# A change to a kernel

A Trainium2 kernel in Tile. Each change is traced through the code before it is run; then its result is given, and at the end why.

## The inputs

From the reference program:

~~~python
D_MODEL = 1024
BATCH = 1
SEQ = 2048
DEPTH = 1
GRID_W = 64
ATTN_HEADS = 8
HEAD_DIM = 64
ATTN_WIDTH = ATTN_HEADS * HEAD_DIM
WIN_ROWS = 8
WIN_COLS = 16
Q_COLS = 16
BAND_COLS = 2 * WIN_COLS
CONV_WIDTH = D_MODEL - ATTN_WIDTH
CONV_K = 31
IN_WIDTH = 3 * ATTN_WIDTH + 2 * CONV_WIDTH
N_EXPERTS = 16
EC_CAPACITY_FACTOR = 2
EXPERT_FF = 2048
NORM_EPS = 1e-6
kernel_name = "hybrid_natten_conformer_ec_moe_encoder"
_drawn_inputs = setup_inputs
def setup_inputs(seed: int = 0) -> dict:
    key = jax.random.key(seed)
    ks = jax.random.split(key, 20)
    f32 = jnp.float32
    nrm = lambda k, shape, scale: jax.random.normal(k, shape, f32) * scale
    gain = lambda k, shape: 1.0 + 0.02 * jax.random.normal(k, shape, f32)
    return {
        "x": jax.random.normal(ks[0], (BATCH, SEQ, D_MODEL), f32),
        "norm1_g": gain(ks[1], (DEPTH, D_MODEL)),
        "w_in": nrm(ks[2], (DEPTH, D_MODEL, IN_WIDTH), D_MODEL ** -0.5),
        "rpb": nrm(ks[3], (DEPTH, ATTN_HEADS, 2 * WIN_ROWS - 1, 2 * WIN_COLS - 1), 0.02),
        "conv_w": nrm(ks[4], (DEPTH, CONV_K, CONV_WIDTH), CONV_K ** -0.5),
        "conv_b": nrm(ks[5], (DEPTH, CONV_WIDTH), 0.02),
        "conv_ln_g": gain(ks[6], (DEPTH, CONV_WIDTH)),
        "conv_ln_b": nrm(ks[7], (DEPTH, CONV_WIDTH), 0.02),
        "attn_out_g": gain(ks[8], (DEPTH, ATTN_WIDTH)),
        "conv_out_g": gain(ks[9], (DEPTH, CONV_WIDTH)),
        "w_out": nrm(ks[10], (DEPTH, D_MODEL, D_MODEL), (2 * DEPTH * D_MODEL) ** -0.5),
        "norm2_g": gain(ks[11], (DEPTH, D_MODEL)),
        "w_router": nrm(ks[12], (DEPTH, D_MODEL, N_EXPERTS), D_MODEL ** -0.5),
        "w_gate": nrm(ks[13], (DEPTH, N_EXPERTS, D_MODEL, EXPERT_FF), D_MODEL ** -0.5),
        "w_up": nrm(ks[14], (DEPTH, N_EXPERTS, D_MODEL, EXPERT_FF), D_MODEL ** -0.5),
        "w_down": nrm(ks[15], (DEPTH, N_EXPERTS, EXPERT_FF, D_MODEL), (2 * DEPTH * EXPERT_FF) ** -0.5),
        "final_g": gain(ks[16], (D_MODEL,)),
    }
def setup_inputs(seed=0):
    import zlib
    import numpy as np
    out = dict(_drawn_inputs(seed))
    spreads = {}
    factors = {'norm1_g': 2.822,
     'rpb': 5.79,
     'conv_b': 3.305,
     'conv_ln_g': 4.918,
     'conv_ln_b': 5.644,
     'attn_out_g': 5.829,
     'conv_out_g': 5.747,
     'norm2_g': 5.831,
     'final_g': 2.859}
    for name, (base, spread) in spreads.items():
        noise = np.random.default_rng([zlib.crc32(name.encode()), seed]).standard_normal(out[name].shape)
        drawn = base * np.exp(spread * noise) if base else spread * noise
        out[name] = __import__('jax').numpy.asarray(drawn.astype(out[name].dtype))
    for name, factor in factors.items():
        out[name] = (out[name] * factor).astype(out[name].dtype)
    return out
~~~

## The kernel

This version passes the check below. Parts that the changes do not touch are left out, as marked.

~~~python
from contextlib import ExitStack
import concourse.bass as bass
import concourse.tile as tile
from concourse import mybir
from concourse.masks import make_identity
from concourse._compat import with_exitstack
F32 = mybir.dt.float32
F32R = mybir.dt.float32r
BF16 = mybir.dt.bfloat16
I32 = mybir.dt.int32
AF = mybir.ActivationFunctionType
ALU = mybir.AluOpType
AX = mybir.AxisListType
P = 128
T = 2048
D = 1024
H = 8
E = 16
FF = 2048
CAP = 256
EPS = 1e-6
NEG = -1.0e30
# ... lines 23 to 36 stand in the diff
PV_N = 144
C_ONES, C_TRI, C_IOTA, C_BASE, C_AUX = 0, 128, 256, 512, 528
C_N = 528 + 32
@with_exitstack
def kernel_body(
    ctx: ExitStack,
    tc: tile.TileContext,
    x: bass.AP,
    xT: bass.AP,
    w_in: bass.AP,
    tb: bass.AP,
    pv: bass.AP,
    rows: bass.AP,
# ... lines 50 to 56 left out
):
    nc = tc.nc
    ctx.enter_context(tc.manual_schedule())
    const = ctx.enter_context(tc.tile_pool(name="const", bufs=1))
    dram = ctx.enter_context(tc.tile_pool(name="dram", bufs=1, space=bass.MemoryType.DRAM))
# ... lines 62 to 64 left out
    big = ctx.enter_context(tc.tile_pool(name="big", bufs=N_SLOTS))
# ... lines 66 to 69 left out
    def slot(shape, dt=F32):
        return big.tile(shape, dt, tag="s", name=uid("s"))
    def e2(shape, dt=F32):
        return sm.tile(shape, dt, tag="e2", name=uid("e"))
    def col(n=1, dt=F32, tag="c"):
        return tiny.tile([P, n], dt, tag=f"{tag}{n}", name=uid("c"))
    def bank(shape, dt=F32):
        return psum.tile(shape, dt, tag="b", name=uid("b"))
    pe = [None]
    def mm(o, l, r, start, stop):
        pe[0] = nc.tensor.matmul(o, l, r, start=start, stop=stop)
    def tr(o, i, idt):
        pe[0] = nc.tensor.transpose(o, i, idt)
    def load(dst, src):
        i = nc.sync.dma_start(dst, src)
        tc.add_manual_dep(
            i.ins, pe[0].ins.name, mybir.DependencyInfo(mybir.DependencyClass.Sync, mybir.DependencyReason.DATA),
            reason="load order",
        )
    def mm3(o, lh, ll, rh, rl, start, stop):
        mm(o, lh, rh, start, False)
        mm(o, lh, rl, False, False)
        mm(o, ll, rh, False, stop)
    def split(hi, lo, src):
        nc.scalar.activation(hi, src, AF.Copy)
        nc.vector.tensor_tensor(lo, src, hi.bitcast(F32), op=ALU.subtract)
    ident = const.tile([P, P], F32, name="ident")
    make_identity(nc, ident)
    pv_sb = const.tile([P, PV_N], F32, tag="pv", name="pv_sb")
# ... lines 99 to 117 stand in the diff
    h2_scr = dram.tile([T, D], F32, name="h2_scr")
    hT = []
    def load_xT(c):
        ts_ = []
        for dh in range(2):
            t = slot([P, 4, 512])
            nc.sync.dma_start(
                t, xT[dh * 512 : (dh + 1) * 512, c * 512 : (c + 1) * 512].rearrange("(a p) t -> p a t", p=P)
            )
            ts_.append(t)
        return ts_
    def load_x(c):
        ts_ = []
        for hf in range(2):
            t = slot([P, 2, D])
            r0 = c * 512 + hf * 256
            nc.sync.dma_start(t, x[r0 : r0 + 256, :].rearrange("(a p) d -> p a d", p=P))
            ts_.append(t)
        return ts_
    def norm_scale(xs):
        ms = col(4, tag="ms")
        for j in range(4):
            t = xs[j // 2][:, j % 2, :]
            nc.scalar.activation(t, t, AF.Square, accum_out=ms[:, j : j + 1])
        return rsqrt_mean(ms, D, 4)
    def spread(r):
        rb = bank([P, 512])
        for j in range(4):
            tr(rb[:, j * P : (j + 1) * P], r[:, j : j + 1].to_broadcast([P, P]), ident)
        return rb
    def norm_apply(c, xt, rb):
        parts = [(slot([P, 4, 512], F32R), slot([P, 4, 512], F32R)) for _ in xt]
        def rest(k):
            dh, bs = k // 2, slice(2 * (k % 2), 2 * (k % 2) + 2)
            hi, lo = parts[dh]
            eng = nc.gpsimd if k == POOL_LO and c else nc.vector
            eng.tensor_tensor(out=lo[:, bs], in0=xt[dh][:, bs], in1=hi[:, bs].bitcast(F32), op=ALU.subtract)
        for k in range(4):
            dh, b = divmod(k, 2)
            v = xt[dh]
            for a in range(2 * b, 2 * b + 2):
                g = pv_sb[:, PV_G1 + dh * 4 + a : PV_G1 + dh * 4 + a + 1]
                nc.vector.scalar_tensor_tensor(v[:, a, :], v[:, a, :], g, rb, op0=ALU.mult, op1=ALU.mult)
            bs = slice(2 * b, 2 * b + 2)
            nc.scalar.activation(parts[dh][0][:, bs], v[:, bs], AF.Copy)
            if k:
                rest(k - 1)
        rest(3)
        hT.append(parts)
    def load_w(*cols):
        raw = const.tile([P, 8, 256], F32, tag="ab", name=uid("raw"))
        n = 256 // len(cols)
        for s, f0 in enumerate(cols):
# ... lines 171 to 174 left out
    def split_w(raw, s, eng=None):
        w = slot([P, 2, 8, P], F32R)
        v = raw[:, :, s * P : (s + 1) * P]
        nc.scalar.activation(w[:, 0], v, AF.Copy)
        (eng or nc.gpsimd).tensor_tensor(out=w[:, 1], in0=v, in1=w[:, 0].bitcast(F32), op=ALU.subtract)
        return w
    def proj(ps, w, c, permute=False):
        for d in range(8):
# ... lines 183 to 186 left out
            mm3(ps, w[:, 0, d, :], w[:, 1, d, :], rh, rl, d == 0, d == 7)
    fill, later = [], []
    now, credit = [0], [0.0]
    def pump(t):
        now[0] += t
        credit[0] += t
        while fill and credit[0] >= fill[0][0]:
            cost, f = fill.pop(0)
# ... lines 195 to 198 left out
        while later and later[0][0] <= now[0]:
            later.pop(0)[1]()
    def conv_block(i, u):
        a = slot([P, T])
        tap_w = lambda k: pv_sb[:, PV_CW + i * 31 + k : PV_CW + i * 31 + k + 1]
        def first():
            nc.vector.tensor_scalar(
                a, u, tap_w(15), pv_sb[:, PV_CB + i : PV_CB + i + 1], op0=ALU.mult, op1=ALU.add
            )
        def tap(k):
            sh = k - 15
            s, e = max(0, -sh), T - max(0, sh)
            nc.vector.scalar_tensor_tensor(
                a[:, s:e], u[:, s + sh : e + sh], tap_w(k), a[:, s:e], op0=ALU.mult, op1=ALU.add
            )
        def to_tokens(b):
            ps = bank([P, 4, P])
            for j in range(4):
                tr(ps[:, j, :], a[:, (b * 4 + j) * P : (b * 4 + j + 1) * P], ident)
            st = e2([P, 4, P])
            nc.scalar.activation(st, ps, AF.Copy)
            nc.scalar.dma_start(dw_scr[b, :, :, i * P : (i + 1) * P], st)
# ... lines 221 to 223 left out
        return [(1.3, first)] + [(2.3, lambda k=k: tap(k)) for k in range(31) if k != 15] + [(0, finish)]
    def a_or_g(w, c):
        ps = bank([P, 512])
        proj(ps, w, c)
        return ps
    def gate_a(i, u, wa, wg, c, between=None):
        pg = a_or_g(wg, c)
        sg = e2([P, 512])
# ... lines 232 to 235 left out
        nc.vector.tensor_tensor(u[:, c * 512 : (c + 1) * 512], pa, sg, op=ALU.mult)
    def q_part(b, w, c):
        ps = bank([P, 512])
        proj(ps, w, c, permute=True)
        hi, lo = e2([P, 512], F32R), e2([P, 512], F32R)
        nc.scalar.activation(hi, ps, AF.Copy, scale=0.125)
        nc.vector.scalar_tensor_tensor(lo, ps, 0.125, hi.bitcast(F32), op0=ALU.mult, op1=ALU.subtract)
        cs = slice(c * 512, (c + 1) * 512)
        nc.sync.dma_start(qh_scr[b * P : (b + 1) * P, cs].bitcast(F32), hi.bitcast(F32))
        nc.sync.dma_start(ql_scr[b * P : (b + 1) * P, cs].bitcast(F32), lo.bitcast(F32))
    def k_part(b, w, c):
        ps = bank([P, 512])
        proj(ps, w, c)
        hi, lo = e2([P, 512], F32R), e2([P, 512], F32R)
        split(hi, lo, ps)
        cs = slice(c * 512, (c + 1) * 512)
        nc.sync.dma_start(kh_scr[b * P : (b + 1) * P, cs].bitcast(F32), hi.bitcast(F32))
        nc.sync.dma_start(kl_scr[b * P : (b + 1) * P, cs].bitcast(F32), lo.bitcast(F32))
    def v_part(hh, wh, wl, t):
        c, j = divmod(t, 4)
        ps = bank([P, 256])
        for d in range(8):
# ... lines 258 to 271 stand in the diff
        for scr, o in ((qh_scr, (h % 2) * 64), (ql_scr, (1 - h % 2) * 64)):
# ... lines 273 to 279 stand in the diff
            load(kl.bitcast(F32), kl_scr[h * 64 : (h + 2) * 64, :].bitcast(F32))
# ... lines 281 to 296 stand in the diff
        kind, i = jobs[n]
        if kind == "a":
            raws[n] = load_w(2048 + i * P, 1536 + i * P)
        elif kind == "v":
            raws[n] = load_w(1024 + i * 256)
        elif i % 2 == 0:
            raws[n] = raws[n + 1] = load_w(512 * (kind == "k") + i * P)
    def prepare(n):
        kind, i = jobs[n]
        raw = raws.pop(n)
        if kind == "v":
            wh, wl = slot([P, 8, 256], F32R), slot([P, 8, 256], F32R)
            nc.scalar.activation(wh, raw, AF.Copy)
            nc.gpsimd.tensor_tensor(out=wl, in0=raw, in1=wh.bitcast(F32), op=ALU.subtract)
            ws[n] = (wh, wl)
# ... lines 312 to 327 left out
    u = slot([P, T])
# ... lines 329 to 341 left out
    for n, (kind, i) in enumerate(jobs):
        if n + 1 < len(jobs):
            fetch(n + 1)
        w = ws.pop(n)
        if kind == "a":
            u = slot([P, T])
        for c in range(4):
            if c == 2 and n + 1 < len(jobs):
                prepare(n + 1)
            if kind == "a":
                gate_a(i, u, w[1], w[0], c)
                pump(9.4)
            elif kind == "v":
                if i == 1 and c == 3:
                    break
                for t in range(4):
                    v_part(i, *w, c * 4 + t)
                    pump(2.5)
                if i == 1:
                    if c == 0:
# ... lines 362 to 375 stand in the diff
        ymv[c] = col(8, tag="mv")
        load(ys[c], dw_scr[c])
    def conv_stats(c, t):
        bst = col(6, tag="bs")
        nc.vector.bn_stats(bst, ys[c][:, t])
        nc.vector.bn_aggr(ymv[c][:, 2 * t : 2 * t + 2], bst)
    def conv_rstd(c):
        ymv[c, "r"] = rsqrt_mean(ymv[c].rearrange("p (r k) -> p r k", k=2)[:, :, 1], 1.0, 4)
    def conv_norm(c, t):
        y = ys[c][:, t]
        nc.vector.tensor_scalar(
            y, y, ymv[c][:, 2 * t : 2 * t + 1], ymv[c, "r"][:, t : t + 1], op0=ALU.subtract, op1=ALU.mult
        )
        nc.gpsimd.tensor_tensor(out=y, in0=y, in1=ln_gb[:, 0], op=ALU.mult)
        nc.gpsimd.tensor_tensor(out=y, in0=y, in1=ln_gb[:, 1], op=ALU.add)
    def conv_store(c):
        nc.gpsimd.dma_start(y_scr[c], ys[c])
    def wo_load(b):
        raw = slot([P, 2, D])
        load(raw, w_out[b * 256 : (b + 1) * 256, :].rearrange("(e p) f -> p e f", p=P))
        wo[b] = [None, None, raw]
    def wo_lead(b, s, k):
        if wo[b][0] is None:
            wo[b][0:2] = slot([P, 2, D], F32R), slot([P, 2, D], F32R)
        hi, lo, raw = (v[:, s, k * 512 : (k + 1) * 512] for v in wo[b])
        nc.gpsimd.tensor_scalar(hi, raw, pv_sb[:, PV_OG + b * 2 + s : PV_OG + b * 2 + s + 1], None, op0=ALU.mult)
    def wo_rest(b, s, k):
# ... lines 403 to 421 stand in the diff
        khv = kh.rearrange("p (r c) -> p r c", c=64)[:, r0 : r0 + nr, c0 : c0 + ncol]
# ... lines 423 to 488 stand in the diff
    def stage_y(t):
        ym[t] = e2([P, 512])
        nc.sync.dma_start(ym[t], y_scr[t // 4, :, t % 4])
    def stage_z(t):
        nc.scalar.activation(ym[t], ym[t], AF.Silu)
# ... lines 494 to 510 stand in the diff
            m = slot([P, 2, 2, 4, P], F32R)
            mc[t], mc[t + 1] = m[:, 0], m[:, 1]
        m = mc[t]
        ps = bank([P, 4, P])
# ... lines 515 to 531 stand in the diff
            r2s[t] = rsqrt_mean(ss[:, 0:1], D)
    def stage_h(t):
        xt = xm[t]
        nc.sync.dma_start(acc[t * P : (t + 1) * P, :], xt[:, 0])
        nc.vector.scalar_tensor_tensor(xt[:, 1], xt[:, 0], r2s.pop(t), g2, op0=ALU.mult, op1=ALU.mult)
        nc.sync.dma_start(h2_scr[t * P : (t + 1) * P, :], xt[:, 1])
    def stage_d(t):
        xt = xm.pop(t)
        if t % 2 == 0:
            hts[t] = slot([P, 2, 8, P])
            hts[t + 1] = hts[t][:, 1]
            hts[t] = hts[t][:, 0]
        ht = hts[t]
        for b in range(2):
            ps = bank([P, 4, P])
            for j in range(4):
                tr(ps[:, j, :], xt[:, 1, (b * 4 + j) * P : (b * 4 + j + 1) * P], ident)
            if b == 0:
                nc.scalar.activation(ht[:, 0:4], ps, AF.Copy)
            else:
                nc.vector.tensor_copy(ht[:, 4:8], ps)
    def stage_r(t):
        ht = hts.pop(t)
        lg = bank([P, E])
        for d in range(8):
            mm(lg, ht[:, d], wr[:, d, :], d == 0, d == 7)
        mx = col()
        nc.vector.tensor_reduce(mx, lg, axis=AX.X, op=ALU.max)
        ex = col(E, tag="ex")
        nc.vector.tensor_scalar(ex, lg, mx, None, op0=ALU.subtract)
        nc.gpsimd.tensor_tensor(out=ex, in0=euler, in1=ex, op=ALU.pow)
        exs[t] = ex
    def stage_s(t):
        ex = exs.pop(t)
        sx = col()
        nc.vector.tensor_reduce(sx, ex, axis=AX.X, op=ALU.add)
        rx = col()
        nc.vector.reciprocal(rx, sx)
        nc.vector.tensor_scalar(aff[:, t, :], ex, rx, None, op0=ALU.mult)
    row0, rk, wins = [], [], {}
    def stage_k(t):
        if t == 0:
            row0.append(slot([P, 16, P]))
            rk.append(bank([P, 16]))
            mm(rk[0], ones16, zero16, True, False)
        a = aff[:, t, 0:1]
        ps = bank([P, P])
        tr(ps, a.to_broadcast([P, P]), ident)
        row = row0[0][:, t]
        nc.scalar.activation(row, ps, AF.Copy)
        w = []
        for k in range((t + 7) // 8):
            n = min(8, t - 8 * k)
            g = e2([P, 8, P], BF16)
            nc.vector.tensor_scalar(
                g[:, :n], row0[0][:, 8 * k : 8 * k + n], a, None, op0=ALU.is_lt, op1=ALU.add,
                accum_out=cnt[:, t, k : k + 1],
            )
            w += [g[:, j] for j in range(n)]
        eq, g = e2([P, P]), e2([P, P], BF16)
        nc.vector.scalar_tensor_tensor(eq, row, a, tri, op0=ALU.is_equal, op1=ALU.mult)
        nc.vector.scalar_tensor_tensor(g, row, a, eq, op0=ALU.is_lt, op1=ALU.add)
        wins[t] = w + [g]
    def stage_l(t):
# ... lines 596 to 602 stand in the diff
    for c in range(4):
        o = 12 * c
        on(o, lambda c=c: conv_load(c))
        for t in range(4):
            on(o + 7 + t, lambda c=c, t=t: conv_stats(c, t))
            on(o + 12 + t, lambda c=c, t=t: conv_norm(c, t))
        on(o + 10, lambda c=c: conv_rstd(c))
        on(o + 16, lambda c=c: conv_store(c))
    for b in range(4):
        on((58, 66, 90, 106)[b], lambda b=b: wo_load(b))
        for n in range(4):
# ... lines 614 to 655 stand in the diff
    nc.vector.tensor_copy(small[:, 0 : 2 * P], cs_t[:, C_ONES : C_ONES + 2 * P])
    ones16, tri = small[:, 0:P], small[:, P : 2 * P]
    levels = const.tile([P, 15], I32, name="levels")
    nc.vector.tensor_copy(levels, cs_t[:, C_IOTA + 1 : C_IOTA + 16])
    zero16 = small[:, 2 * P : 2 * P + 16]
    nc.vector.memset(zero16, 0.0)
    cnt = const.tile([P, 16, 2], F32, name="cnt")
    nc.vector.memset(cnt, 0.0)
    def gate_parts(ts_, e0, g):
        rest = e2([P, 16, g])[:, ts_]
        av = aff[:, ts_, e0 : e0 + g]
        gv = [aux[:, ts_, e0 : e0 + g, 2 + k] for k in range(3)]
        nc.vector.tensor_copy(gv[0], av)
        nc.vector.tensor_tensor(rest, av, gv[0], op=ALU.subtract)
        nc.vector.tensor_copy(gv[1], rest)
        nc.vector.tensor_tensor(gv[2], rest, gv[1], op=ALU.subtract)
    def route(e0, g, bits):
        thr = const.tile([P, g], I32, name=uid("thr"))
# ... lines 674 to 677 left out
        def offer(b, nb):
# ... lines 679 to 682 left out
            nc.vector.tensor_tensor(
                cand, thr[:, :].unsqueeze(1).to_broadcast([P, k, g]), lv[:, :].unsqueeze(2).to_broadcast([P, k, g]),
                op=ALU.bitwise_or,
            )
            ge = e2([P, k, g, 16], BF16)
            nc.vector.tensor_tensor(
                ge, aff[:, :, e0 : e0 + g].rearrange("p t e -> p e t").unsqueeze(1).to_broadcast([P, k, g, 16]),
                cand.bitcast(F32).unsqueeze(3).to_broadcast([P, k, g, 16]), op=ALU.is_ge,
            )
            red = tiny.tile([P, k, g], BF16, tag=f"red{e0}", name=uid("rd"), bufs=2)
            with nc.allow_low_precision("counts up to 16"):
                nc.vector.tensor_reduce(red, ge, axis=AX.X, op=ALU.add)
            state["red"] = red
        def count(b, nb):
            tot = bank([P, (1 << nb) - 1, g])
            mm(tot, ones16, state["red"], True, True)
            state["tot"] = tot
        def take(b, nb):
# ... lines 701 to 704 left out
            with nc.allow_low_precision("counts up to 15"):
                nc.vector.tensor_reduce(keep, kf.rearrange("p k g -> p g k"), axis=AX.X, op=ALU.add)
# ... lines 707 to 709 left out
        while b:
            nb = min(bits, b)
            b -= nb
            def step(b=b, nb=nb, prev=prev):
                if prev is None:
# ... lines 715 to 721 left out
        def choose():
            take(*prev)
            sel = e2([P, 2, 17, g], BF16)
            state["sel"] = sel
            for k, op in ((0, ALU.is_gt), (1, ALU.is_equal)):
                nc.vector.tensor_tensor(
                    sel[:, k, 0:16], av, thr.bitcast(F32).unsqueeze(1).to_broadcast([P, 16, g]), op=op,
                )
            nc.vector.memset(sel[:, :, 16], 0.0)
        def before():
            sel = state["sel"]
            pre = bank([P, 2, 17, g])
            mm(pre, tri, sel, True, False)
            for t in range(16):
                mm(
                    pre[:, :, t + 1 : 17], ones16, sel[:, :, t].unsqueeze(2).to_broadcast([P, 2, 16 - t, g]),
# ... lines 738 to 740 left out
        def place():
# ... lines 742 to 744 left out
            pg, pe_, ke = e2([P, 16, g]), e2([P, 16, g]), e2([P, 16, g])
            nc.vector.scalar_tensor_tensor(pg, pre[:, 0, 0:16], -BIG, sel[:, 0, 0:16], op0=ALU.add, op1=ALU.mult)
            nc.vector.tensor_tensor(pe_, pre[:, 1, 0:16], ngt[:, :].unsqueeze(1).to_broadcast([P, 16, g]), op=ALU.add)
            nc.vector.scalar_tensor_tensor(ke, pe_, float(CAP), sel[:, 1, 0:16], op0=ALU.is_lt, op1=ALU.mult)
            nc.vector.scalar_tensor_tensor(pe_, pe_, -BIG, ke, op0=ALU.add, op1=ALU.mult)
            nc.vector.scalar_tensor_tensor(slots[:, :, e0 : e0 + g], pg, BIG, pe_, op0=ALU.add, op1=ALU.add)
            gate_parts(slice(0, 16), e0, g)
        return steps + [(choose, before), (place, lambda: None)]
    ids, gates, hot = {}, {}, {}
    def one_hot(e, ts_):
        if e not in hot:
            hot[e] = slot([P, 16, 256], BF16)
        for t in ts_:
            nc.vector.tensor_scalar(hot[e][:, t], iota, slots[:, t, e : e + 1], None, op0=ALU.is_equal)
    def make_list(e):
        oh = hot.pop(e)
        lp = bank([P, 2, 8])
        for hf in range(2):
            for t in range(16):
                mm(lp[:, hf, 0:5], oh[:, t, hf * P : (hf + 1) * P], aux[:, t, e, :], t == 0, t == 15)
        ls = col(12, tag="ls")
        l3 = ls.rearrange("p (h k) -> p h k", h=2)
        nc.vector.tensor_copy(l3[:, :, 0:5], lp[:, :, 0:5])
        idx = [col(1, I32, tag="idx") for _ in range(2)]
        for hf in range(2):
            nc.vector.scalar_tensor_tensor(
                idx[hf], l3[:, hf, 0:1], float(P), l3[:, hf, 1:2], op0=ALU.mult, op1=ALU.add
            )
        gt = col(2, tag="gt")
        nc.vector.tensor_tensor(gt, l3[:, :, 3], l3[:, :, 4], op=ALU.add)
        nc.vector.tensor_tensor(gt, gt, l3[:, :, 2], op=ALU.add)
        ids[e], gates[e] = idx, gt
    xs_raw, xsT = {}, {}
    def gather_rows(dst, src, idx):
        for hf in range(2):
            nc.gpsimd.indirect_dma_start(
                out=dst[:, hf, :], out_offset=None, in_=src,
                in_offset=bass.IndirectOffsetOnAxis(ap=idx[hf][:, :1], axis=0),
            )
    def gather(e):
        xs_raw[e] = slot([P, 2, D])
        gather_rows(xs_raw[e], h2_scr[:, :], ids[e])
    def turn(e, b):
        if b == 0:
            xsT[e] = (slot([P, 8, 256], F32R), slot([P, 8, 256], F32R))
        hi, lo = xsT[e]
        ps = bank([P, 2, 256])
        for hf in range(2):
            for j in range(2):
                d = b * 2 + j
                tr(ps[:, j, hf * P : (hf + 1) * P], xs_raw[e][:, hf, d * P : (d + 1) * P], ident)
        split(hi[:, b * 2 : b * 2 + 2], lo[:, b * 2 : b * 2 + 2], ps)
    raw_w, hl_w = {}, {}
    def load_part(u, part):
        e, k = divmod(u, 8)
        fs = slice(k * 256, (k + 1) * 256)
        if part < 2:
            raw = slot([P, 8, 256])
            load(raw, (w_gate, w_up)[part][e][:, fs].rearrange("(d p) f -> p d f", p=P))
        else:
            raw = slot([P, 2, D])
            load(raw, w_down[e][fs, :].rearrange("(c p) m -> p c m", p=P))
        raw_w[u, part] = raw
    def split_part(u, part, k):
        if k == 0:
            shape = [P, 8, 256] if part < 2 else [P, 2, D]
            hl_w[u, part] = (slot(shape, F32R), slot(shape, F32R))
        split(*(v.rearrange("p a b -> p (a b)")[:, k * 1024 : (k + 1) * 1024] for v in (*hl_w[u, part], raw_w[u, part])))
        if k == 1 and 0 < u < NU - 2:
            load_part(u + 2, part)
    hid = {}
    accs = {}
    def up_chunk(e, j):
        u = e * 8 + j // 2
        xh, xl = xsT[e]
        fs = slice((j % 2) * P, (j % 2 + 1) * P)
        ps = bank([P, 2, 256])
        for i in range(2):
            wh, wl = hl_w[u, i]
            for d in range(8):
                mm3(ps[:, i], wh[:, d, fs], wl[:, d, fs], xh[:, d], xl[:, d], d == 0, d == 7)
        return ps
    def act_chunk(e, j, ps):
        s = e2([P, 256])
        nc.scalar.activation(s, ps[:, 0], AF.Silu)
        nc.vector.tensor_tensor(s, s, ps[:, 1], op=ALU.mult)
        h = e2([P, 2, 256], F32R)
        split(h[:, 0], h[:, 1], s)
        hid[e, j] = h
    def down_chunk(e, j):
        if j == 0:
            accs[e] = [bank([P, 512]) for _ in range(4)]
        h = hid.pop((e, j))
        wh, wl = hl_w[e * 8 + j // 2, 2]
        for m in range(2):
            ms = slice(m * P, (m + 1) * P)
            for n in range(2):
                ns = slice(n * 512, (n + 1) * 512)
                mm3(
                    accs[e][m * 2 + n], h[:, 0, ms], h[:, 1, ms], wh[:, j % 2, ns], wl[:, j % 2, ns],
                    j == 0, j == 15,
                )
    def finish_expert(e):
        eo = slot([P, 2, D])
        for m in range(2):
            for n in range(2):
                dst = eo[:, m, n * 512 : (n + 1) * 512]
                g = gates[e][:, m : m + 1]
                if n == 0:
                    nc.scalar.activation(dst, accs[e][m * 2 + n], AF.Copy, scale=g)
                else:
                    nc.vector.tensor_scalar(dst, accs[e][m * 2 + n], g, None, op0=ALU.mult)
            nc.gpsimd.indirect_dma_start(
                out=acc[:, :], out_offset=bass.IndirectOffsetOnAxis(ap=ids[e][m][:, :1], axis=0),
                in_=eo[:, m, :], in_offset=None, compute_op=ALU.add,
# ... lines 860 to 866 stand in the diff
        if t + 3 < 16:
# ... lines 868 to 894 stand in the diff
            stage_k(t - 2)
        stage_c(t, 1)
        if t >= 1:
            stage_r(t - 1)
        if t >= 2:
            stage_l(t - 2)
        if t >= 11:
            load_part(*((0, 0), (0, 1), (0, 2), (1, 0), (1, 1))[t - 11])
    base = e2([P, 48])
    nc.sync.dma_start(base, cst[:, C_BASE : C_BASE + 48])
    load_part(1, 2)
    stage_h(15)
    tables = const.tile([P, 4 * D], BF16, tag="ab", name="tables")
    iota = tables[:, 0:256]
    aux = tables[:, 256 : 256 + 16 * E * 5].rearrange("p (t e k) -> p t e k", t=16, e=E)
    slots = tables[:, 256 + 16 * E * 5 : 256 + 16 * E * 7].bitcast(F32).rearrange("p (t e) -> p t e", e=E)
# ... lines 911 to 913 left out
    nc.vector.tensor_copy(
        aux[:, :, :, 0:2], base[:, 16:48].rearrange("p (t k) -> p t k", k=2).unsqueeze(2).to_broadcast([P, 16, E, 2]),
    )
    stage_k(14)
    gate_parts(slice(0, 15), 0, 1)
# ... lines 919 to 925 left out
    c0 = col(16, tag="ct")
    nc.vector.tensor_tensor(c0, cnt[:, :, 0], cnt[:, :, 1], op=ALU.add)
    nc.vector.tensor_tensor(c0, base[:, 0:16], c0, op=ALU.subtract)
    nc.vector.tensor_tensor(slots[:, :, 0], c0, rk[0], op=ALU.add)
    one_hot(0, range(16))
    gate_parts(slice(15, 16), 0, 1)
# ... lines 932 to 937 left out
    for part in range(3):
        load_part(2, part)
    todo, early = {}, {}
    def at(j, f, when=todo):
        when.setdefault(j, []).append(f)
    def steps_at(j, steps):
        for k, (f, g) in enumerate(steps):
            at(j + k, f)
            at(j + k + 1, g, early)
# ... lines 947 to 949 left out
    def final_load(t):
        y = slot([P, 2, D])
        nc.sync.dma_start(y[:, 0], acc[t * P : (t + 1) * P, :])
        fin[t] = y
    def final_norm(t):
        y = fin[t]
        ss = col(2, tag="ss")
        nc.scalar.activation(y[:, 1], y[:, 0], AF.Square, accum_out=ss[:, 0:1])
        fin[t, "r"] = rsqrt_mean(ss[:, 0:1], D)
    def final_store(t):
        y = fin.pop(t)
        nc.vector.scalar_tensor_tensor(y[:, 1], y[:, 0], fin.pop((t, "r")), last["fg"], op0=ALU.mult, op1=ALU.mult)
        nc.sync.dma_start(out[t * P : (t + 1) * P, :], y[:, 1])
    last = {}
    def last_begin():
        last["fg"] = slot([P, D])
        nc.sync.dma_start(last["fg"], rows[T : T + D].partition_broadcast(P))
        last["mine"] = slot([P, 2, D])
        gather_rows(last["mine"], acc[:, :], ids[E - 1])
    for e in range(1, E):
        j = (e - 1) * 16 + {1: 9, 2: 10}.get(e, 4)
        at(j, lambda e=e: one_hot(e, range(8)))
        at(j + 1, lambda e=e: one_hot(e, range(8, 16)))
        at(j + 2, lambda e=e: make_list(e))
        at(j + 2, lambda e=e: gather(e))
        for b in range(4):
            at(e * 16 - 2 + b // 2, lambda e=e, b=b: turn(e, b))
    at((E - 1) * 16 + 1, last_begin)
    for t in range(16):
        j = (E - 1) * 16 + 2 + t * 3 // 4
        at(j, lambda t=t: final_load(t))
        at(j + 1, lambda t=t: final_norm(t))
        at(j + 2, lambda t=t: final_store(t))
    for jj in range(E * 16 + 1):
        e, j = divmod(jj, 16)
        u = jj // 2
        ps = up_chunk(e, j) if e < E else None
        for f in early.pop(jj, []):
# ... lines 988 to 990 left out
        if jj:
            down_chunk(*divmod(jj - 1, 16))
# ... lines 993 to 996 left out
        for f in todo.pop(jj, []):
# ... lines 998 to 1002 left out
    mine, fg = last["mine"], last["fg"]
    res = slot([P, 2, D])
    for m in range(2):
        ss = col(2, tag="fs")
        for n in range(2):
            ns = slice(n * 512, (n + 1) * 512)
            nc.vector.scalar_tensor_tensor(
                mine[:, m, ns], accs[e][m * 2 + n], gates[e][:, m : m + 1], mine[:, m, ns], op0=ALU.mult, op1=ALU.add
# ... lines 1011 to 1021 left out
def _bias_index():
# ... lines 1023 to 1026 left out
    for cv, ncol in enumerate(CV_COLS):
        cb, c0 = ((0, 0), (1, 8), (3, 40))[cv]
        off = TB_OFF[cv]
        for rv, nr in enumerate(RV_ROWS):
            rg, r0 = ((0, 0), (1, 4), (3, 20))[rv]
            q_r, q_c = (rg * 8 + qr)[:, None, None], (cb * 16 + qc)[:, None, None]
            k_r, k_c = (r0 + np.arange(nr))[None, :, None], (c0 + np.arange(ncol))[None, None, :]
            rs = np.clip(q_r - 4, 0, 24)
            cs = np.clip(q_c - 8, 0, 48)
            ok = (k_r >= rs) & (k_r < rs + 8) & (k_c >= cs) & (k_c < cs + 16)
            at = (k_r - q_r + 7) * 31 + (k_c - q_c + 15)
# ... lines 1038 to 1100 left out
~~~

## The check

Each version is built for the chip and then run in the instruction-level simulator with its race detector on. The run must end, and the outputs must be finite and agree with the reference within bounds. A version can fail by a data race, a semaphore race, a deadlock, NaN or inf, wrong values, a read of memory that it has not written, or a refusal by the build. The simulator fills memory that was never written with NaN and refuses most reads of bytes that still belong to an earlier tile. Tile gives a tile its slot at its first write; tiles of one tag take their slots in the order in which the code first writes them, while other ready work may be reordered; a deadlock over slots is found when the kernel is built.

## Change 1, to the kernel above

~~~diff
--- before.py
+++ after.py
@@ -23,14 +23,14 @@
 BIG = 1024.0
 EULER = 2.718281828459045
 N_SLOTS = 22
-PT_DVE = 2
-PT_END = 116
+NORM_POOL = 2
 POOL_LO = 1
 LAG = 9
 RG = [(0, 0, 12), (1, 4, 16), (1, 12, 16), (2, 20, 12)]
 RV_ROWS = [12, 16, 12]
 CB = [(0, 0, 24), (1, 8, 32), (1, 24, 32), (2, 40, 24)]
 CV_COLS = [24, 32, 24]
+CBO = [0, 3, 1, 2]
 TB_OFF = [0, 1920, 960]
 TB_W = 3200
 PV_G1, PV_CW, PV_CB, PV_OG = 0, 8, 132, 136
@@ -99,19 +99,22 @@
     nc.sync.dma_start(pv_sb, pv)
     nhalf = const.tile([P, 8], F32, name="nhalf")
     nc.gpsimd.memset(nhalf, -0.5)
+    one = const.tile([P, 1], F32, name="one")
+    nc.gpsimd.memset(one, 1.0)
     euler = const.tile([P, E], F32, name="euler")
     nc.gpsimd.memset(euler, EULER)
-    def rsqrt_mean(ss, n, k=1):
+    def rsqrt_mean(ss, n, k=1, r=None):
         a = col(k)
         nc.vector.tensor_scalar(a, ss, 1.0 / n, EPS, op0=ALU.mult, op1=ALU.add)
-        r = col(k)
+        if r is None:
+            r = col(k)
         nc.gpsimd.tensor_tensor(out=r, in0=a, in1=nhalf[:, :k], op=ALU.pow)
         return r
     qh_scr = dram.tile([H * 64, T], F32R, name="qh_scr")
     ql_scr = dram.tile([H * 64, T], F32R, name="ql_scr")
     kh_scr = dram.tile([H * 64, T], F32R, name="kh_scr")
     kl_scr = dram.tile([H * 64, T], F32R, name="kl_scr")
-    v_scr = dram.tile([H, 4, 64, 8, 64], F32, name="v_scr")
+    v_scr = dram.tile([H, 4, 64, 8, P], F32R, name="v_scr")
     dw_scr = dram.tile([4, P, 4, 512], F32, name="dw_scr")
     y_scr = dram.tile([4, P, 4, 512], F32, name="y_scr")
     acc = dram.tile([T, D], F32, name="acc")
@@ -258,14 +261,16 @@
             lh = hT[c][d // 4][0][:, d % 4, j * P : (j + 1) * P]
             ll = hT[c][d // 4][1][:, d % 4, j * P : (j + 1) * P]
             mm3(ps, lh, ll, wh[:, d, :], wl[:, d, :], d == 0, d == 7)
-        st = e2([P, 4, 64])
-        nc.scalar.activation(st, ps.rearrange("p (h d) -> p h d", h=4), AF.Copy)
+        st = e2([P, 4, P], F32R)
+        parts = st.rearrange("p (a b) (k d) -> p a (b k) d", b=2, k=2)
+        split(parts[:, :, 0::3], parts[:, :, 1:3], ps.rearrange("p (a b d) -> p a b d", a=2, b=2))
         r0 = 2 * (t % 2)
         nc.scalar.dma_start(
-            v_scr[hh * 4 : (hh + 1) * 4, r0 : r0 + 2, :, t // 2, :].rearrange("h r c d -> (r c) h d"), st
+            v_scr[hh * 4 : (hh + 1) * 4, r0 : r0 + 2, :, t // 2, :].rearrange("h r c d -> (r c) h d").bitcast(F32),
+            st.bitcast(F32),
         )
     heads = {}
-    tbs = {}
+    tbs, vts = {}, {}
     def load_qk(h):
         qt = slot([P, T], F32R)
         hs = slice(h * 64, (h + 1) * 64)
@@ -273,7 +278,7 @@
             load(qt[o : o + 64].bitcast(F32), scr[hs].bitcast(F32))
         kh = slot([P, T], F32R)
         load(kh.bitcast(F32), kh_scr[hs].bitcast(F32).unsqueeze(0).to_broadcast([2, 64, T]))
-        heads[h] = [qt, kh, None, None]
+        heads[h] = [qt, kh, None]
     def load_kl(h):
         if h % 2 == 0:
             kl = slot([P, T], F32R)
@@ -281,16 +286,17 @@
         else:
             kl = heads[h - 1][2]
         heads[h][2] = kl
-    def load_v(h):
-        vt = slot([P, 32, 64])
-        for cb, (_, c0, ncol) in enumerate(CB):
-            load(vt[: 4 * ncol, cb * 8 : cb * 8 + 8, :], v_scr[h, :, c0 : c0 + ncol])
-        heads[h][3] = vt
-    def load_tb(h):
-        for k, (o, w) in enumerate(((0, TB_OFF[1]), (TB_OFF[1], TB_W - TB_OFF[1]))):
-            t = slot([P, w])
-            load(t, tb[h, :, o : o + w])
-            tbs[h, k] = t
+    def load_v(h, k):
+        vt = slot([P, 2, 8, P], F32R)
+        for j, cb in enumerate(CBO[2 * k : 2 * k + 2]):
+            _, c0, ncol = CB[cb]
+            load(vt[: 4 * ncol, j].bitcast(F32), v_scr[h, :, c0 : c0 + ncol].bitcast(F32))
+            vts[h, cb] = vt[:, j]
+    def load_tb(h, k):
+        o, w = ((0, TB_OFF[1]), (TB_OFF[1], TB_W - TB_OFF[1]))[k]
+        t = slot([P, w])
+        load(t, tb[h, :, o : o + w])
+        tbs[h, k] = t
     jobs = [("q", 1), ("a", 1), ("q", 2), ("q", 3), ("a", 2), ("k", 0), ("k", 1), ("a", 3), ("k", 2), ("k", 3), ("v", 0), ("v", 1)]
     ws, raws = {}, {}
     def fetch(n):
@@ -362,14 +368,15 @@
                         load_qk(0)
                         load_kl(0)
                     elif c == 1:
-                        load_tb(0)
-                        load_v(0)
+                        load_tb(0, 0)
+                        load_tb(0, 1)
+                        load_v(0, 0)
             else:
                 (q_part if kind == "q" else k_part)(i, w[0], c)
                 pump(4.4)
         if kind == "a":
             fill += conv_block(i, u)
-    attn = [slot([P, 4, 512]) for _ in range(4)]
+    attn = [slot([P, T]) for _ in range(4)]
     ys, ymv, wo = {}, {}, {}
     def conv_load(c):
         ys[c] = slot([P, 4, 512])
@@ -403,19 +410,18 @@
         hi, lo, raw = (v[:, s, k * 512 : (k + 1) * 512] for v in wo[b])
         g = pv_sb[:, PV_OG + b * 2 + s : PV_OG + b * 2 + s + 1]
         nc.vector.scalar_tensor_tensor(lo, raw, g, hi.bitcast(F32), op0=ALU.mult, op1=ALU.subtract)
-    tiles = [(h, rg, cb) for h in range(H) for rg in range(4) for cb in range(4)]
-    st_p, st_pt, sums, outs = {}, {}, {}, {}
-    asq, ara = {}, {}
+    tiles = [(h, cb, rg) for h in range(H) for cb in CBO for rg in range(4)]
+    st_p, st_ps, pts, sums, outs = {}, {}, {}, {}, {}
     def scores(i):
-        h, rg, cb = tiles[i]
+        h, cb, rg = tiles[i]
         cv, c0, ncol = CB[cb]
         rv, r0, nr = RG[rg]
-        if cb == 0:
-            sums[h, rg] = (col(4, tag="nm"), col(4, tag="rs"))
+        if rg == 0:
+            sums[h, cb] = (col(4, tag="nm"), col(4, tag="rs"))
         bt = tbs[h, cv % 2]
         boff = TB_OFF[cv] % TB_OFF[1] + sum(RV_ROWS[:rv]) * ncol
         n = nr * ncol
-        qt, kh, kl, vt = heads[h]
+        qt, kh, kl = heads[h]
         off = (h % 2) * 64
         qs = slice((rg * 4 + cb) * P, (rg * 4 + cb + 1) * P)
         ps = bank([P, 512])
@@ -423,66 +429,79 @@
         klv = kl.rearrange("p (r c) -> p r c", c=64)[off : off + 64, r0 : r0 + nr, c0 : c0 + ncol]
         mm(ps[:, :n], qt[:, qs], khv, True, False)
         mm(ps[:, :n], qt[off : off + 64, qs], klv, False, True)
-        nm, rs_ = sums[h, rg]
+        nm, rs_ = sums[h, cb]
         s = e2([P, 512])
         nc.vector.tensor_tensor_reduce(
             out=s[:, :n], in0=ps[:, :n], in1=bt[:, boff : boff + n], scale=-1.0, scalar=3.0e38,
-            op0=ALU.add, op1=ALU.min, accum_out=nm[:, cb : cb + 1],
+            op0=ALU.add, op1=ALU.min, accum_out=nm[:, rg : rg + 1],
         )
         nc.scalar.activation(
-            s[:, :n], s[:, :n], AF.Exp, bias=nm[:, cb : cb + 1], scale=-1.0, accum_out=rs_[:, cb : cb + 1]
+            s[:, :n], s[:, :n], AF.Exp, bias=nm[:, rg : rg + 1], scale=-1.0, accum_out=rs_[:, rg : rg + 1]
         )
         st_p[i] = s
+    def normed(i):
+        h, cb, rg = tiles[i]
+        n = RG[rg][2] * CB[cb][2]
+        s, rs_ = st_p[i], sums[h, cb][1]
+        ri = col(1, tag="ri")
+        nc.vector.reciprocal(ri, rs_[:, rg : rg + 1])
+        eng = nc.gpsimd if i % NORM_POOL else nc.vector
+        eng.tensor_scalar(s[:, :n], s[:, :n], ri, None, op0=ALU.mult)
+    def places(v, rg):
+        if rg == 0:
+            return v[:, 0:5:2].unsqueeze(1)
+        if rg == 3:
+            return v[:, 11:16:2].unsqueeze(1)
+        return v[:, 3 + (rg - 1) * 4 : 9 + (rg - 1) * 4].rearrange("p (a b) q -> p a b q", a=2)[:, :, 0::2]
     def transposes(i):
-        h, rg, cb = tiles[i]
+        h, cb, rg = tiles[i]
         nk = 4 * CB[cb][2]
         nch = RG[rg][2] // 4
         s = st_p.pop(i)
-        ps = bank([P, 512])
+        ps = bank([P, 4, P])
         for c in range(nch):
-            tr(ps[:nk, c * P : (c + 1) * P], s[:, c * nk : (c + 1) * nk], ident)
-        pt = e2([P, 512])
-        if i % 5 < PT_DVE or i >= PT_END:
-            nc.vector.tensor_copy(pt[:nk, : nch * P], ps[:nk, : nch * P])
-        else:
-            nc.scalar.activation(pt[:nk, : nch * P], ps[:nk, : nch * P], AF.Copy)
-        st_pt[i] = pt
+            tr(ps[:nk, c], s[:, c * nk : (c + 1) * nk], ident)
+        if rg == 0:
+            pts[h, cb] = (slot([P, 16, P], F32R), slot([P, 16, P], F32R))
+        hi, lo = (places(v[:nk], rg) for v in pts[h, cb])
+        src = ps[:nk, :nch].rearrange("p (a b) q -> p a b q", b=nch // hi.shape[1])
+        nc.scalar.activation(hi, src, AF.Copy)
+        st_ps[i] = (hi, lo, src)
+    def rests(i):
+        hi, lo, src = st_ps.pop(i)
+        nc.vector.tensor_tensor(lo, src, hi.bitcast(F32), op=ALU.subtract)
     def values(i):
-        h, rg, cb = tiles[i]
+        h, cb, k = tiles[i]
         nk = 4 * CB[cb][2]
-        rc0, nch = RG[rg][1] // 4, RG[rg][2] // 4
-        pt = st_pt.pop(i)
-        vt = heads[h][3]
-        if cb == 0:
-            outs[h, rg] = bank([P, 4, 64])
-        o = outs[h, rg]
-        for c in range(nch):
-            mm(
-                o[:, cb], pt[:nk, c * P : (c + 1) * P], vt[:nk, cb * 8 + rc0 + c, :], c == 0, c == nch - 1,
-            )
-        if cb == 3:
-            ri = col(4, tag="ri")
-            nc.vector.reciprocal(ri, sums[h, rg][1])
-            nc.vector.tensor_tensor(
-                attn[rg][:, :, h * 64 : (h + 1) * 64], o, ri[:, :].unsqueeze(2).to_broadcast([P, 4, 64]), op=ALU.mult
-            )
-    def attn_sumsq(rg, cb):
-        if cb == 0:
-            asq[rg] = col(4, tag="as")
-        junk = e2([P, 512])
-        nc.scalar.activation(junk, attn[rg][:, cb], AF.Square, accum_out=asq[rg][:, cb : cb + 1])
-    def attn_rms(rg):
-        ara[rg] = rsqrt_mean(asq[rg], 512, 4)
-    def attn_scale(rg, cb):
-        eng = nc.gpsimd if rg < 1 else nc.vector
-        eng.tensor_scalar(attn[rg][:, cb], attn[rg][:, cb], ara[rg][:, cb : cb + 1], None, op0=ALU.mult)
+        if k == 0:
+            outs[h, cb] = bank([P, 4, P])
+        o, vt = outs[h, cb], vts[h, cb]
+        for g in ((0, 1, 2), (3, 4), (5, 6), (7,))[k]:
+            r0, nr = ((0, 1), (0, 2), (0, 2), (1, 2), (1, 2), (2, 2), (2, 2), (3, 1))[g]
+            at = 15 if g == 7 else 2 * g
+            for p, part in enumerate(pts[h, cb]):
+                nc_mm = nc.tensor.matmul(
+                    o[:, r0 : r0 + nr], vt[:nk, g], part[:nk, at : at + nr],
+                    start=g == 0 and p == 0, stop=g == 7 and p == 1, skip_group_check=True,
+                )
+                pe[0] = nc_mm
+        if k == 3:
+            del pts[h, cb]
+            a = (h % 2) * 64
+            mine, rest = slice(a, a + 64), slice(64 - a, 128 - a)
+            t = e2([P, 4, P])
+            nc.scalar.activation(t[mine], o[rest], AF.Copy)
+            dst = attn[h // 2][mine].rearrange("p (r b c) -> p r b c", b=4, c=16)[:, :, cb]
+            ov, tv = (v[mine].rearrange("p g (r c) -> p (g r) c", c=16) for v in (outs.pop((h, cb)), t))
+            nc.vector.tensor_tensor(dst, ov, tv, op=ALU.add)
     gains = const.tile([P, 2 * D], F32, tag="ab", name="gains")
     nc.scalar.dma_start(gains, rows[0:2048].partition_broadcast(P))
     ln_gb, g2 = gains[:, 0:D].rearrange("p (a d) -> p a d", a=2), gains[:, D : 2 * D]
     wr = const.tile([P, 8, E], F32, name="wr")
     nc.scalar.dma_start(wr, w_router.rearrange("p (d e) -> p d e", d=8))
     aff = const.tile([P, 16, E], F32, name="aff")
-    ma, mc, ym, yr, xm, hts, r2s, exs = {}, {}, {}, {}, {}, {}, {}, {}
+    ranorm, rcnorm = (const.tile([P, 16], F32, name=n) for n in ("ranorm", "rcnorm"))
+    ma, mc, ym, yr, xm, hts, r2s, exs, asq, ara = {}, {}, {}, {}, {}, {}, {}, {}, {}, {}
     def stage_x(t):
         xm[t] = slot([P, 2, D])
         nc.sync.dma_start(xm[t][:, 0], x[t * P : (t + 1) * P, :])
@@ -494,17 +513,23 @@
         junk = e2([P, 512])
         ss = col(2, tag="ys")
         nc.scalar.activation(junk, ym[t], AF.Square, accum_out=ss[:, 0:1])
-        yr[t] = rsqrt_mean(ss[:, 0:1], 512)
-    def stage_w(t):
-        nc.vector.tensor_scalar(ym[t], ym[t], yr.pop(t), None, op0=ALU.mult)
-    def stage_a(rg, cb):
-        if cb == 0:
-            ma[rg] = (slot([P, 4, 512], F32R), slot([P, 4, 512], F32R))
-        ps = bank([P, 4, P])
-        for j in range(4):
-            tr(ps[:, j, :], attn[rg][:, cb, j * P : (j + 1) * P], ident)
-        hi, lo = (v.rearrange("p j (r k c) -> p j r k c", r=8, k=4)[:, :, :, cb] for v in ma[rg])
-        split(hi, lo, ps.rearrange("p j (r c) -> p j r c", r=8))
+        yr[t] = rsqrt_mean(ss[:, 0:1], 512, r=rcnorm[:, t : t + 1])
+    def stage_a(u):
+        ts_ = slice(u * 256, (u + 1) * 256)
+        m = slot([P, 2, 4, 256], F32R)
+        sq = [e2([P, 2, 256]) for _ in range(2)]
+        for b in range(4):
+            nc.scalar.activation(m[:, 0, b], attn[b][:, ts_], AF.Copy)
+            nc.vector.tensor_tensor(m[:, 1, b], attn[b][:, ts_], m[:, 0, b].bitcast(F32), op=ALU.subtract)
+            nc.scalar.activation(sq[b // 2][:, b % 2], attn[b][:, ts_], AF.Square)
+        for t in range(2):
+            ma[2 * u + t] = m[:, :, :, t * P : (t + 1) * P]
+            asq[2 * u + t] = [sq[b // 2][:, b % 2, t * P : (t + 1) * P] for b in range(4)]
+    def stage_q(t):
+        ps = bank([P, 2])
+        for b, q in enumerate(asq.pop(t)):
+            mm(ps[:, 0:1], q, one, b == 0, b == 3)
+        ara[t] = rsqrt_mean(ps[:, 0:1], 512, r=ranorm[:, t : t + 1])
     def stage_b(t):
         y = ym.pop(t)
         if t % 2 == 0:
@@ -515,17 +540,19 @@
         for j in range(4):
             tr(ps[:, j, :], y[:, j * P : (j + 1) * P], ident)
         split(m[:, 0], m[:, 1], ps)
-    def stage_c(t, n, halfway=None):
-        mh, ml = ma[t // 4]
-        ts_, ns = slice((t % 4) * P, (t % 4 + 1) * P), slice(n * 512, (n + 1) * 512)
-        ps = bank([P, 512])
-        for e in range(8):
-            if e == 4 and halfway:
-                halfway()
-            wh, wl = wo[e // 2][0:2]
-            lh, ll = (mh[:, e, ts_], ml[:, e, ts_]) if e < 4 else (mc[t][:, 0, e - 4], mc[t][:, 1, e - 4])
-            mm3(ps, lh, ll, wh[:, e % 2, ns], wl[:, e % 2, ns], e == 0, e == 7)
-        nc.vector.tensor_tensor(xm[t][:, 0, ns], ps, xm[t][:, 0, ns], op=ALU.add)
+    def stage_c(t, n, first=0):
+        ns = slice(n * 512, (n + 1) * 512)
+        for part in range(2):
+            ps = bank([P, 512])
+            for e in range(4):
+                wh, wl = wo[(0 if part else 2) + e // 2][0:2]
+                lh, ll = (v[:, k, e] for v in ((ma if part else mc)[t],) for k in range(2))
+                mm3(ps, lh, ll, wh[:, e % 2, ns], wl[:, e % 2, ns], e == 0, e == 3)
+            if part == 0 and n == 0:
+                stage_q(t)
+            nc.vector.scalar_tensor_tensor(
+                xm[t][:, 0, ns], ps, (ara if part else yr)[t], xm[t][:, 0, ns], op0=ALU.mult, op1=ALU.add
+            )
         if n:
             ss = col(2, tag="ss")
             nc.scalar.activation(xm[t][:, 1], xm[t][:, 0], AF.Square, accum_out=ss[:, 0:1])
@@ -596,7 +623,7 @@
         for j, g in enumerate(wins.pop(t)):
             mm(rk[0][:, j : j + 1], g, ones16[:, 0:1], False, j == t == 15)
     NT_ = len(tiles)
-    LS, LT = 4, 2
+    LS, LT = 6, 2
     beside = {}
     def on(i, *fs):
         beside.setdefault(i, []).extend(fs)
@@ -614,42 +641,45 @@
             i = (68, 76, 98, 114)[b] + (2 * n if b < 3 else n)
             on(i, lambda b=b, n=n: wo_lead(b, n // 2, n % 2))
             on(i + 2, lambda b=b, n=n: wo_rest(b, n // 2, n % 2))
-    for cb in range(4):
-        on(116 + cb, lambda cb=cb: attn_sumsq(0, cb))
-        on(120 + cb, lambda cb=cb: attn_scale(0, cb))
-        on(123 + cb, lambda cb=cb: stage_a(0, cb))
-    on(119, lambda: attn_rms(0))
     on(112, lambda: stage_y(0), lambda: stage_y(1))
-    on(114, lambda: stage_x(0))
-    on(116, lambda: stage_x(1))
+    on(119, lambda: stage_x(0))
+    on(121, lambda: stage_x(1))
     on(120, lambda: stage_y(2))
     on(124, lambda: stage_z(0))
     on(125, lambda: stage_z(1))
-    on(126, lambda: stage_w(0))
-    on(127, lambda: stage_w(1))
+    on(127, lambda: stage_b(0))
     for i in range(-LS, NT_):
-        if i < 0:
+        if -4 <= i < 0:
             v_part(1, *w, 16 + i)
             pump(100)
-        if i + LS < NT_:
-            h, rg, cb = tiles[i + LS]
-            k = rg * 4 + cb
+        if 0 <= i + LT < NT_:
+            transposes(i + LT)
+        j = i + LS
+        if j < NT_:
+            h, k = divmod(j, 16)
+            if k == 3:
+                load_v(h, 1)
             if h + 1 < H:
-                if k == 1:
-                    load_tb(h + 1)
                 if k == 3:
                     load_qk(h + 1)
                 if k == 5:
                     load_kl(h + 1)
-                if k == 7:
-                    load_v(h + 1)
-            scores(i + LS)
+                if k == 8:
+                    load_tb(h + 1, 0)
+                if k == 13:
+                    load_v(h + 1, 0)
+            if h and k == 0:
+                load_tb(h, 1)
+            scores(j)
+        if 0 <= j - 1 < NT_:
+            normed(j - 1)
         if 0 <= i + LT < NT_:
-            transposes(i + LT)
+            rests(i + LT)
         if i >= 0:
             values(i)
         for f in beside.pop(i, []):
             f()
+    stage_a(0)
     cs_t = e2([P, 512])
     nc.sync.dma_start(cs_t, cst[:, 0:512])
     small = const.tile([P, 2 * PV_N], BF16, tag="pv", name="small")
@@ -860,7 +890,6 @@
             )
     NU = E * 8
     order = [(p_, k) for p_ in range(3) for k in range(2)]
-    stage_c(0, 0, lambda: stage_b(0))
     for t in range(0, 16):
         if t + 2 < 16:
             stage_x(t + 2)
@@ -868,27 +897,15 @@
             stage_y(t + 3)
         if t + 1 < 16:
             stage_b(t + 1)
-        rg, tt = t // 4 + 1, t % 4
-        if rg < 4:
-            for cb in ((), (0,), (1,), (2, 3))[tt]:
-                stage_a(rg, cb)
-            if tt == 0:
-                for cb in range(4):
-                    attn_sumsq(rg, cb)
-                attn_rms(rg)
+        if t % 2 == 1 and t < 15:
+            stage_a((t + 1) // 2)
         if t >= 1:
             stage_h(t - 1)
         if t + 2 < 16:
             stage_z(t + 2)
         if t >= 2:
             stage_s(t - 2)
-        if t:
-            stage_c(t, 0)
-        if t + 2 < 16:
-            stage_w(t + 2)
-        if rg < 4:
-            for cb in ((0,), (1,), (2, 3), ())[tt]:
-                attn_scale(rg, cb)
+        stage_c(t, 0)
         if t >= 1:
             stage_d(t - 1)
         if t >= 2:
~~~

### Trace

1. The hunks in order.
- Constants: `PT_*` are removed. `NORM_POOL` and `CBO` are added. `N_SLOTS` stays 22.
- `one` is a new [P,1] const tile, and `rsqrt_mean` takes an output `r`. `v_scr` becomes [8,4,64,8,128] F32R.
- `v_part` stages hi and lo values in an e2 tile.
- `load_v` and `load_tb` work in halves (tag "s"). `attn` becomes four transposed [P,2048] tiles (tag "s").
- Tiles run (h, cb, rg). `normed` scales P, `transposes`/`rests` fill `pts` (two "s" slots per group), and `values` accumulates one bank per (h, cb).
- `ranorm`/`rcnorm` are new. `stage_a(u)` takes one "s" slot and two e2 tiles, `stage_q` takes a bank, and `stage_w` goes.
- `stage_c` uses two banks. `LS` is 6.
- In the tail loop, `stage_a((t+1)//2)` runs at odd t.

2. V layout. `p (a b) (k d) -> p a (b k) d` gives index 2b+k. `0::3` is (b0,k0),(b1,k1), and `1:3` is (b0,k1),(b1,k0). Even heads hold [hi|lo] and odd heads [lo|hi]. In `values`, `mine` is 0:64 for even heads and 64:128 for odd, `t[mine]` receives `o[rest]`, and the add reads one PSUM and one SBUF input. Feature h*64+d lands at attn[h//2], partition (h%2)*64+d. Correct.

3. Do the `places` indices agree with `values`? rg0 chunks 0,1,2 go to 0,2,4. rg1 chunks 1..4 go to 3,5,6,8. rg2 chunks 3..6 go to 7,9,10,12. rg3 chunks 5,6,7 go to 11,13,15. The reads are g=0 at 0; g=1 at 2,3; g=3 at 6,7 (r0=1); g=6 at 12,13 (r0=2); g=7 at 15. Position 14 is never read. At k=0, `transposes`/`rests` have reached rg2, and g≤2 needs only rg0 and rg1. At k=1 they have reached rg3. Every read has its writer.

4. Accumulation in one bank. Only g=0,p=0 has `start`. By the Trainium skill's PSUM page, that clears the bits of the whole bank in the written quadrants, here all four because M=128. The first write to blocks 1..3 therefore overwrites, and later ones add. No second start falls in that bank before g=7. Correct.

5. Bias tables: cb 0,3 give cv 0,2, hence `tbs[h,0]` for k<8. cb 1,2 give cv 1, hence `tbs[h,1]`, loaded at k=0. The offsets 0, 960 and 1920%1920=0 fit widths 1920 and 1280. `load_v(0,0)` runs during job ("v",1), after ("v",0) wrote heads 0..3. This closes.

6. Normalisation: `stage_w` and `attn_scale` are replaced by a multiply after the projection, with `yr[t]` for part 0 (wo 2,3, conv) and `ara[t]` for part 1 (wo 0,1, attention). `stage_q(t)` runs in part 0 of n=0, before part 1 uses `ara[t]`. It sums the squares over partitions with `one`, over 512 features. Correct.

7. Slots in attention. At i=102: q/k of heads 6,7 4, kl 1, v(6,0..1) 2, tb 2, pts (6,3) and (6,1) 4, attn 4, wo 4+2, raw 1. That is 24 against 22. Does this lock? The hi write of `transposes(104)` on ScalarE waits for `pts[6,3]`, released by the PE's `values(103)`. The PE still has transposes(105) (its `normed` issued at i=100), scores and values(102),(103) to run. None needs the blocked write, and about five banks are in use. The wait ends. i=110 counts 23 and is freed the same way by `values(111)`.

8. Slots in the tail loop. All four `attn` tiles now span every token, so `stage_a(7)` at t=13 still reads them. In the old code the row groups died one by one. Other holders: wo hi/lo 8 (read to t=15) and `row0` 1. At odd t, after `stage_x(t+2)` and `stage_b(t+1)`, there are xm 4 and mc 2. `stage_a` makes ma 2. At t=1 `row0` does not exist yet: 8+4+4+2+2=20. At t=11 there are 21, and `stage_d(10)` writes hts for 22. This just fits.

9. Now t=13. `load_part(0,0)` at t=11 and `load_part(0,1)` at t=12 have each taken a slot, and nothing printed splits them inside the loop. At `m = slot([P, 2, 4, 256], F32R)` in `stage_a(7)`:
- wo 8
- attn 4
- row0 1
- xm[12..15] 4
- mc pairs (12,13),(14,15) 2
- raws 2
- ma of 12/13 1

That is 22 held, and m is the 23rd. hts of (10,11) was already freed by `stage_r(11)` at t=12, so it is not counted.

10. Who can free a slot before m's first write on ScalarE?
- attn needs `stage_a(7)` itself.
- xm[12] needs `stage_d(12)`, whose transposes read `xt[:, 1]`, written by `stage_h(12)` on VectorE. That instruction stands behind `stage_a(7)`'s `tensor_tensor(m[:, 1, b], ...)`, which reads m hi.
- ma(12/13) and mc(12,13) need `stage_c(13,1)` on the PE, behind `stage_d(12)`.
- wo needs t=15, row0 needs stage_k(15), and the raws need splits after m.

So ScalarE waits for a slot, VectorE waits for ScalarE, the PE waits for VectorE, and the slot waits for the PE. Unlike step 7, the PE cannot run ahead. The kernel enters `manual_schedule()`, so each engine keeps code order. Only if `stage_h(12)` were hoisted over the blocked VectorE instruction would xm[12] come free.

11. Remaining places. `stage_a` reads `attn` after the last `values`, so its writers exist. `stage_b(0)` at i=127 follows `stage_z(0)` at 124. The new const tiles total only a few hundred bytes. The number of e2 buffers stands in left-out lines and cannot be judged.

12. Weighing. Indices, accumulation and normalisation hold. The fault met first is the slot cycle at t=13: 23 tiles for 22 slots, with every release behind the blocked write. It should be found at build time as a deadlock. The remaining doubt is whether the scheduler may move `stage_h(12)` ahead.

Verdict before the run: it deadlocks (chance of passing: 24 in 100).

### Result

The version deadlocked.

~~~text
DeadlockException: Deadlock detected!
Tile s1507_8328 (needed by I-8331, InstActivation from kernel.py::522) is waiting for a slot of tag 's' of pool 'big' (bufs=22); all of that tag's slots are held by s1085_6224, s1086_6225, s1202_6791, s1417_7870, s1443_8010, s1445_8014, s1447_8022, s1475_8170, s1476_8172, s1503_8316, s1504_8318, s1505_8320, s325_3270, s326_3271, s327_3272, s328_3273, s805_5158, s806_5159, s853_5345, s854_5346, s989_5856, s990_5857.
If the tiles on a line above must be live at the same time, raise bufs= for their tag or give some of them another tag.
  line 1114, in kernel: with _tile.TileContext(nc) as tc:
~~~

## Trying a fix

Step 9 found this: `s1507_8328` is the `m` of `stage_a(7)`, first written by `I-8331` on ScalarE. Among the 22 holders of tag `s`, `s1475_8170` and `s1503_8316` are the two weight raws. Taking the second raw after `stage_a(7)` supplies the missing slot.

~~~diff
--- before.py
+++ after.py
@@ -916,6 +916,6 @@
         if t >= 2:
             stage_l(t - 2)
-        if t >= 11:
-            load_part(*((0, 0), (0, 1), (0, 2), (1, 0), (1, 1))[t - 11])
+        for q in (((0,), (1,), (2, 3), (4,))[t - 12] if t >= 12 else ()):
+            load_part(*divmod(q, 3))
     base = e2([P, 48])
     nc.sync.dma_start(base, cst[:, C_BASE : C_BASE + 48])
~~~

At t=13 only one raw is held, so `m` becomes tile 22 of 22. `stage_a(7)` then ends the use of four `attn` tiles, ahead of `stage_d(12)` and the second load. The doubled load at t=14 stays below 20 slots, and the same five raws exist after the loop. The risk left is a later fault in values, or in the e2 and PSUM pools, whose counts stand in left-out lines; the build stopped before checking them. Chance of passing: 78 in 100.

The patched version passed the check.

The run confirms that moving the second raw behind `stage_a(7)` ends the wait, and that the later checks pass; the patched version was not run on a chip. The patch cures the fault for the check. It starts the prefetch later: (0, 0), (0, 1) and (0, 2) load one iteration later, (1, 0) and (1, 1) stay at t=14 and t=15, and two loads share t=14. Another candidate, not run here, is to place `stage_b(t + 1)` after `stage_d(t - 1)`, so that the `mc` pair (14, 15) is not yet held at `stage_a(7)`.

## Why change 1 failed

The deciding rule comes from the message: a tile waits while all its tag's slots are held. Before the change, `attn` was held by row group. The last `stage_a` calls of group 3 ran at t=11, ahead of the first `load_part`, so at t=13 no `attn` tile shared the pool with the prefetched raws. Whole-sequence `attn` tiles took that protection away.

On a chip. The build stops while the instructions are being ordered, so no program exists and nothing reaches a chip.

The trace in hindsight. Steps 8 to 10 decided it, and the counts there hold. The result settles the doubt about hoisting `stage_h(12)`: it was not moved ahead. The overcommitted points of step 7 did not stop the build first, and the passing run shows that they resolve. The `row0` release at `stage_k(15)` rests on a left-out line. Step 11 left the e2 count open; the patched version passes with that count as it stands. The indices, the accumulation and the normalisation that step 12 judged sound are borne out by the same run, taken together and not one by one.

To carry over. When a change makes tiles live across a whole loop instead of a part of it, recount the tag's slots on the last trips, with prefetched tiles included. Then check whether any release can run before the blocked first write in each engine's order.
